# A change to a kernel

A Trainium2 kernel in raw Bass. Each change is traced through the code before it is run; then its result is given, and at the end why.

## The inputs

From the reference program:

~~~python
D_MODEL = 1024
BATCH = 1
SEQ = 512
DEPTH = 1
D_BRANCH = 512
N_BRANCHES = 3
EPS = 1e-6
GMLP_CHUNK = 128
GMLP_GROUPS = 4
GMLP_GDIM = D_BRANCH // GMLP_GROUPS
GLA_HEADS = 4
GLA_DK = D_BRANCH // 2 // GLA_HEADS
GLA_DV = D_BRANCH // GLA_HEADS
GLA_GATE_RANK = 16
GLA_GATE_TAU = 16.0
GLA_CHUNK = 64
DSA_HEADS = 4
DSA_HDIM = D_BRANCH // DSA_HEADS
DSA_IDX_HEADS = 4
DSA_IDX_DIM = 64
DSA_QBLOCK = 128
DSA_TOPK_MAX = 256
N_BUCKETS = 32
MAX_DISTANCE = 128
N_GROUPS = 4
EXPERTS_PER_GROUP = 4
N_EXPERTS = N_GROUPS * EXPERTS_PER_GROUP
D_EXPERT = 256
TOPK_IN_GROUP = 2
IN_SIZES = (
    D_BRANCH, D_BRANCH,
    GLA_HEADS * GLA_DK, GLA_HEADS * GLA_DK,
    GLA_HEADS * GLA_DV, GLA_HEADS * GLA_DV,
    GLA_GATE_RANK,
    DSA_HEADS * DSA_HDIM, DSA_HEADS * DSA_HDIM, DSA_HEADS * DSA_HDIM,
    DSA_IDX_HEADS * DSA_IDX_DIM, DSA_IDX_DIM, DSA_IDX_HEADS,
    N_BRANCHES * D_MODEL,
)
N_IN = sum(IN_SIZES)
MIX_WIDTH = D_MODEL
HEAD_DIM = 64
NSA_HEADS = 8
CONV_K = 3
def setup_inputs(seed=0):
    out = dict(first_inputs(seed))
    for name, value in second_inputs(seed + 1).items():
        if name != "x":
            out[name + "_2"] = value
    return out
def setup_inputs(seed=0):
    import zlib
    import numpy as np
    out = dict(_drawn_inputs(seed))
    spreads = {}
    factors = {'gmlp_ln_g': 5.03,
     'gmlp_ln_b': 32.152,
     'gmlp_b_s': 3.288,
     'gla_b_gate': 6.562,
     'gla_norm_g': 3.509,
     'dsa_qnorm_g': 8.0,
     'dsa_knorm_g': 8.0,
     'rel_bias': 2.714,
     'b_branch_gate': 4.902,
     'b_group': 49.258,
     'b_router': 55.357}
    for name, (base, spread) in spreads.items():
        noise = np.random.default_rng([zlib.crc32(name.encode()), seed]).standard_normal(out[name].shape)
        drawn = base * np.exp(spread * noise) if base else spread * noise
        out[name] = __import__('jax').numpy.asarray(drawn.astype(out[name].dtype))
    for name, factor in factors.items():
        out[name] = (out[name] * factor).astype(out[name].dtype)
    return out
~~~

## The kernel

This version passes the check below. Parts that the changes do not touch are left out, as marked.

~~~python
from contextlib import ExitStack
import numpy as np
import concourse.bass as bass
from concourse import mybir
from concourse.alu_op_type import AluOpType as ALU
ACT = mybir.ActivationFunctionType
F32 = mybir.dt.float32
F32R = mybir.dt.float32r
U32 = mybir.dt.uint32
AX = mybir.AxisListType
P = 128
S = 512
ST = S // P
D = 1024
KD = D // P
NEG = -1e30
NOT_ADMITTED = -3e38
PIECE = 16
RAW_SLOTS = 3
SPLIT_SLOTS = 2
# ... lines 21 to 24 left out
TOPK = 128
NCMP = S // 16 - 1
LEVELS = 8
# ... lines 28 to 38 left out
COL, NCOL = offsets(COLS)
ROW, NROW = offsets(ROWS)
CON, NCONST = offsets(CONST)
# ... lines 42 to 49 stand in the diff
NPIECES = sum(n for _, n in STREAM)
# ... lines 51 to 54 left out
SPLITS, NSPLITS = offsets({"h1": 8, "ya": 4, "yb": 4, "yc": 4, "merged": 8, "h2": 8,
# ... lines 56 to 58 left out
def build(nc, stream, xT, memT, cols_d, rows_d, const_d, wsT, gate2_d, relT, onehot, router_d,
          cw1_d, cw2_d, peT, out):
    ctx = ExitStack()
    with ctx:
        sems = {}
        def sem(name):
            if name not in sems:
                sems[name] = ctx.enter_context(nc.semaphore("s_" + name))
            return sems[name]
        def sb(name, shape, dt=F32):
            return ctx.enter_context(nc.sbuf_tensor("b_" + name, shape, dt))
        raw = sb("raw", [P, RAW_SLOTS, PIECE * P])
        whi = sb("whi", [P, SPLIT_SLOTS, PIECE * P], F32R)
        wlo = sb("wlo", [P, SPLIT_SLOTS, PIECE * P], F32R)
        hhi = sb("hhi", [P, KD, S], F32R)
        hlo = sb("hlo", [P, KD, S], F32R)
        ahi = sb("ahi", [P, KD, S], F32R)
        alo = sb("alo", [P, KD, S], F32R)
        X = sb("x", [P, KD, S])
        Y = sb("y", [P, KD, S])
        con = sb("con", [P, NCONST])
        cols = sb("cols", [P, NCOL])
        mod = sb("mod", [P, 48])
        cact = sb("cact", [P, 8])
# ... lines 83 to 92 left out
        def ar(off, n):
            assert off + n <= ARENA, (off, n)
            return arena[:, off:off + n]
        def tiles(ap, n):
            return ap.rearrange("p (a n) -> p a n", a=n)
        Xf = X[:, :, :].rearrange("p k s -> p (k s)")
        Yf = Y[:, :, :].rearrange("p k s -> p (k s)")
        ident = con[:, CON["ident"]:CON["ident"] + P]
        ones = con[:, CON["ones"]:CON["ones"] + P]
# ... lines 102 to 106 left out
        eps = cols[:, COL["eps"]:COL["eps"] + 1]
        def col(name, i=0, n=1):
            return cols[:, COL[name] + i:COL[name] + i + n]
        bn = small[:, 0:24].rearrange("p (c n) -> p c n", c=4)
        mv = small[:, 24:32].rearrange("p (c n) -> p c n", c=4)
        lnr = small[:, 32:36]
# ... lines 113 to 119 left out
        scol = small[:, 216:344]
# ... lines 121 to 127 stand in the diff
        gu_ = tiles(ar(2048, 2048), ST)
        wsm = tiles(ar(4096, 512), 4)
# ... lines 130 to 133 left out
        rg = tiles(Xf[:, 2048:4096], 4)
# ... lines 135 to 141 left out
        og = tiles(ar(0, 2048), 4)
# ... lines 143 to 150 stand in the diff
        eqm = Xf[:, 3072:3584]
        cum = Xf[:, 3584:4096]
# ... lines 153 to 158 stand in the diff
        kc2 = ar(0, 1024).rearrange("p (g t) -> p g t", g=2)
# ... lines 160 to 195 left out
        def mark(ins, *keys):
            marks[0] += 1
            ins.then_inc(sem("matmuls_done"), 1)
            for k in keys:
                done[k] = marks[0]
        jobs1 = [("dsa", T, h, T + 1, (T + 1) * P) for T in range(ST) for h in range(4)]
        jobs2 = []
        for T in range(ST):
# ... lines 204 to 215 left out
        def _(pe):
            def open_bank(key, frees):
                n = len(opened)
                if n >= BANKS:
                    pe.wait_ge(sem(opened[n - BANKS][0]), opened[n - BANKS][1])
                handed[frees] = handed.get(frees, 0) + 1
                opened.append((frees, handed[frees]))
                bank_of[key] = n % BANKS
                return ps[:, n % BANKS, :]
# ... lines 225 to 246 left out
            def linear(key, outs, nk, hi, lo, k0, frees, split_key=None, n=S):
                for m in outs:
                    o = open_bank((key, m), frees(m) if callable(frees) else frees)
                    for k in range(nk):
                        if split_key and m == outs[0]:
                            pe.wait_ge(sem("lo"), SPLITS[split_key] + k + 1)
                        slot, c = weight_tile()
                        ins = three(o[:, 0:n], whi[:, slot, c:c + P], wlo[:, slot, c:c + P],
                                    hi[:, k0 + k, 0:n], lo[:, k0 + k, 0:n], k == 0, k == nk - 1)
                        keys = [(key, m)] if k == nk - 1 else []
                        if here["tile"] == PIECE:
                            piece_over(ins, *keys)
                        elif keys:
                            mark(ins, *keys)
# ... lines 261 to 263 left out
            def linear_tokens(key, width, hi, lo, frees, split_key=None, nt=ST):
                per = PIECE * P // width
                o = [open_bank((key, t), frees) for t in range(nt)]
                for k0 in range(0, KD, per):
                    here["piece"] += 1
                    pe.wait_ge(sem("weights_split"), here["piece"] + 1)
                    slot = here["piece"] % SPLIT_SLOTS
                    for t in range(nt):
                        for k in range(k0, k0 + per):
                            if split_key and t == 0:
                                pe.wait_ge(sem("lo"), SPLITS[split_key] + k + 1)
# ... lines 275 to 283 left out
            def norm_sum(key, n, width=S):
                o = open_bank(key, "mean_square_read")
                for k in range(n):
                    pe.wait_ge(sem("squares"), len(squares) + 1)
                    ins = pe.matmul(o[:, 0:width], ones, sq[len(squares) % 2][:, 0:width],
                                    start=k == 0, stop=k == n - 1)
                    mark(ins, *([key] if k == n - 1 else []))
                    squares.append(marks[0])
            def mod_products(lo_, hi_):
                for n in range(lo_, hi_):
# ... lines 294 to 300 stand in the diff
            for i, (c0, n) in enumerate(((0, REV), (REV, 512), (REV + 512, 512))):
                o = open_bank(("vec", i), "vec_read")
# ... lines 303 to 305 left out
            norm_sum("sum_h1", KD)
# ... lines 307 to 314 stand in the diff
                o = open_bank(("z", a), "z_read")
                mark(pe.matmul(o[:, 0:S], g2[:, a * P:(a + 1) * P], misc[0:16, :], start=True, stop=True), ("z", a))
# ... lines 317 to 321 left out
            for g in range(4):
# ... lines 323 to 325 left out
                o = open_bank(("mix", g), "mix_read")
                for c in range(ST):
# ... lines 328 to 342 stand in the diff
            def level(lv):
                if lv < LEVELS - 1:
                    pe.wait_ge(sem("level_scaled"), 2 * (lv + 1))
                qk_q, qk_k = (qs, ksc) if lv < LEVELS - 1 else (qg, kg)
                for n in range(4):
                    o = open_bank(("level", lv, n), "level_read")
                    r = slice(64 * (n % 2), 64 * (n % 2) + 64)
                    for i in range(4):
                        cs = slice((2 * (n // 2) + i // 2) * P, (2 * (n // 2) + i // 2 + 1) * P)
# ... lines 352 to 360 stand in the diff
                for a in range(2):
# ... lines 362 to 373 left out
            pe.wait_ge(sem("level_read"), 4 * LEVELS)
            for h in range(4):
                r = slice(64 * (h % 2), 64 * (h % 2) + 64)
                o = open_bank(("og", h), "og_read")
                for c in range(ST):
# ... lines 379 to 381 left out
                    if c:
# ... lines 383 to 404 stand in the diff
                    if i < len(jobs):
# ... lines 406 to 434 left out
            pe.wait_ge(sem("rstd_used"), 1 + 4 + 8)
            attention(jobs1, "dsa", dsa_logits, dsa_values, lambda job: ("dsa_out", job[1]), "dsa_out_read")
# ... lines 437 to 452 stand in the diff
                ins = pe.transpose(o[0:16, T * P:(T + 1) * P], scol[:, T * 16:(T + 1) * 16], ident)
            mark(ins, "combT")
# ... lines 455 to 465 stand in the diff
            linear("kskw", range(2), KD, hhi, hlo, 0, "kskw_read")
# ... lines 467 to 537 left out
            pe.wait_ge(sem("lo"), SPLITS["nsa"] + 4)
# ... lines 539 to 560 left out
            pe.wait_ge(sem("lo"), SPLITS["mo"] + 2)
# ... lines 562 to 571 left out
        def bank(key, w=512):
            return ps[:, bank_of[key], 0:w]
        def finished(eng, key):
            eng.wait_ge(sem("matmuls_done"), done[key])
# ... lines 576 to 582 left out
                at += SIZE[k]
# ... lines 584 to 589 stand in the diff
                if wait:
                    act.wait_ge(sem(name), count[name])
            def squares_of(n, src, ready=None, width=S):
                for k in range(n):
                    i = count.get("squares", 0)
                    if i >= 2:
                        act.wait_ge(sem("matmuls_done"), squares[i - 2])
# ... lines 597 to 610 stand in the diff
                if ready:
                    act.wait_ge(sem(ready[0]), ready[1])
                else:
                    act.wait_ge(sem("unsplit"), UNSPLIT[key] + i + 1)
                if free:
                    finished(act, free)
                src = tmp[n % 2] if src is None else src
                if bias is None:
                    run(nc.scalar.activation(dst, src, ACT.Copy), "hi")
                else:
                    run(nc.scalar.activation(dst, src, ACT.Identity, bias=bias), "hi")
            def evacuate(key, dst, name, func=ACT.Copy, scale=1.0, bias=0.0, w=512, src=None):
                finished(act, key)
                src = bank(key, w) if src is None else src
                run(nc.scalar.activation(dst, src, func, scale=scale, bias=bias), name)
# ... lines 626 to 641 left out
            for T in range(ST):
                evacuate(("av", T), gv_[:, T, :], "gelu_v", ACT.Gelu_apprx_tanh)
            for m in range(4):
                evacuate(("au", m), gu_[:, m, :], "gelu_u", ACT.Gelu_apprx_tanh)
            for m in range(4):
                evacuate(("gqk", m), qg[:, m, :] if m < 2 else kg[:, m - 2, :], "gla_qk", scale=0.125 if m < 2 else 1.0)
            for m in range(4):
                finished(act, ("misc", m))
                evacuate(("misc", m), [iq[:, 0, :], iq[:, 1, :], ik, misc][m], "misc_read")
            act.wait_ge(sem("ln_stats"), 4)
            run(nc.scalar.activation(lnr, mv[:, :, 1], ACT.Ln, bias=eps), "ln_log", True)
            run(nc.scalar.activation(lnr, lnr, ACT.Exp, scale=-0.5), "ln_rstd")
            act.wait_ge(sem("lo"), SPLITS["h1"] + KD)
            for T in range(ST):
# ... lines 656 to 669 stand in the diff
                    evacuate((("gate", n), m), tmp[m % 2], "gate_read", ACT.Sigmoid, bias=col("b_gate", 8 * n + m))
            act.wait_ge(sem("lo"), SPLITS["ya"] + 4)
            act.wait_ge(sem("z_read"), 2)
# ... lines 673 to 685 stand in the diff
            act.wait_ge(sem("decay_diff"), LEVELS)
            run(nc.scalar.activation(edec, edec, ACT.Exp), "decay")
            act.wait_ge(sem("khat"), 1)
            for c in range(ST - 1):
# ... lines 690 to 720 stand in the diff
                        kind, T, h, nt, w = jobs[i]
# ... lines 722 to 746 left out
            def dsa_out(T):
                n = SPLITS["yc"] + T
                act.wait_ge(sem("lo"), n - 1)
# ... lines 750 to 756 left out
            act.wait_ge(sem("lo"), SPLITS["yc"] + 4)
# ... lines 758 to 769 left out
            for g in range(EXPERTS // EPG):
                for e in range(EPG * g, EPG * g + EPG):
                    for m in range(2):
                        if 2 * e + m >= 2:
                            act.wait_ge(sem("eu_read"), 2 * e + m - 1)
# ... lines 775 to 785 left out
            act.wait_ge(sem("lo"), SPLITS["n0"] + KD)
# ... lines 787 to 834 left out
            act.wait_ge(sem("lo"), SPLITS["conv"] + 4)
# ... lines 836 to 877 left out
            for g, nt in enumerate(FFN_TILES):
                for m in range(nt):
                    i = 2 * EXPERTS + n
                    if n < 2:
                        act.wait_ge(sem("eu_read"), 2 * EXPERTS)
# ... lines 883 to 891 left out
        def _(dve):
            count = {}
            def run(ins, name="step", wait=True):
                count[name] = count.get(name, 0) + 1
                ins.then_inc(sem("dve_" + name if name == "step" else name), 1)
                if wait:
                    dve.wait_ge(sem("dve_" + name if name == "step" else name), count[name])
            V = nc.vector
            def lo_of(key, i, dst, dst_hi, src=None, bias=None):
                n = SPLITS[key] + i
                assert n == count.get("lo", 0)
                dve.wait_ge(sem("hi"), n + 1)
# ... lines 904 to 906 left out
                    run(V.tensor_tensor(dst, src, hi32, ALU.subtract), "lo")
                else:
                    run(V.scalar_tensor_tensor(dst, src, bias, hi32, op0=ALU.add, op1=ALU.subtract), "lo")
# ... lines 910 to 917 left out
            def wait_rstd():
                count["norms"] = count.get("norms", 0) + 1
                dve.wait_ge(sem("rstd"), count["norms"])
            def normed(n, src, g, w=S):
                def produce(i, dst):
                    run(V.scalar_tensor_tensor(dst, src(i), g(i), rstd[:, 0:w], op0=ALU.mult, op1=ALU.mult),
                        "unsplit")
# ... lines 925 to 959 stand in the diff
                run(V.bn_aggr(mv[:, c, :], bn[:, c, :]), "ln_stats")
            dve.wait_ge(sem("ln_rstd"), 1)
            dve.wait_ge(sem("rows_in"), 16)
            for c in range(ST):
                v = gv_[:, c, :]
                run(V.tensor_scalar(v, v, mv[:, c, 0:1], lnr[:, c:c + 1], ALU.subtract, ALU.mult))
# ... lines 966 to 971 stand in the diff
                run(V.tensor_scalar(zb[:, a * S:(a + 1) * S], bank(("z", a)), col("gla_b", a), None, ALU.add), "z_read")
# ... lines 973 to 983 left out
            run(V.tensor_scalar(edec, edec, 1.0 / 16.0, None, ALU.mult))
# ... lines 985 to 996 stand in the diff
                            "merged_in" if n == 1 else "unsplit")
            def difference(lv):
                half = 1 << lv
# ... lines 1000 to 1002 left out
            difference(0)
# ... lines 1004 to 1010 stand in the diff
                if lv < LEVELS - 1:
                    dve.wait_ge(sem("decay"), lv + 1)
                    dve.wait_ge(sem("decay_lower"), lv + 1)
# ... lines 1014 to 1019 left out
                for n in range(4):
                    finished(dve, ("level", lv, n))
                    mask = levelmask[:, lv, :].bitcast(U32).unsqueeze(1).to_broadcast([P, 4, P])
# ... lines 1023 to 1028 stand in the diff
            run(V.tensor_tensor(edec.rearrange("p (n b) -> p n b", b=P), b_[:, :, P - 1:P].to_broadcast([P, 8, P]), b_,
                                ALU.subtract), "decay_diff")
            dve.wait_ge(sem("decay"), LEVELS + 1)
            run(V.tensor_tensor(flat(ksc), flat(kg), edec, ALU.mult), "khat")
            dve.wait_ge(sem("decay_last"), 1)
            for c in range(ST - 1):
# ... lines 1035 to 1037 left out
                else:
                    for a in range(2):
                        a_ = slice(a * P, (a + 1) * P)
                        run(V.scalar_tensor_tensor(state[:, c, a_], state[:, c - 1, a_], ebl[:, 4 * a + c:4 * a + c + 1],
                                                   bank(("upd", c), 256)[:, a_], op0=ALU.mult, op1=ALU.add),
# ... lines 1043 to 1052 stand in the diff
                for h in range(4):
                    finished(dve, ("idx", T, h))
                    dst = sc if h == 0 else work[:, 0:w]
                    run(V.tensor_scalar(dst, bank(("idx", T, h), w), 0.0, iwt[:, T, h:h + 1], ALU.max, ALU.mult),
                        "index_read")
# ... lines 1058 to 1087 stand in the diff
                def then():
                    dve.wait_ge(sem("dve_step"), count["step"])
# ... lines 1090 to 1140 left out
            def with_bias(bt, scale, o, pb, nt, sem_name):
# ... lines 1142 to 1151 left out
                dve.wait_ge(sem("dve_step"), count["step"])
# ... lines 1153 to 1158 left out
            def dsa_low(i):
# ... lines 1160 to 1165 left out
                lo_of("yc", T, alo[:, 0:4, ts], ahi[:, 0:4, ts], t4)
# ... lines 1167 to 1173 stand in the diff
            for k in range(KD):
                finished(dve, ("wout", k))
                run(V.scalar_tensor_tensor(X[:, k, :], bank(("wout", k)), mod[:, 16 + k:17 + k], X[:, k, :],
                                           op0=ALU.mult, op1=ALU.add), "wout_read")
            run(V.scalar_tensor_tensor(gain[:, :], mod[:, 32:40], 1.0, col("g2", 0, 8), op0=ALU.add, op1=ALU.mult))
            wait_rstd()
            split("h2", KD, normed(KD, lambda k: X[:, k, :], lambda k: gain[:, k:k + 1]), hhi, hlo,
                  bias=lambda k: mod[:, 24 + k:25 + k])
# ... lines 1182 to 1206 left out
            for g in range(4):
                dst = sel if g == 0 else t16
# ... lines 1209 to 1235 left out
            run(V.tensor_copy(combT, ps[0:16, bank_of["combT"], :]), "combT_read")
# ... lines 1237 to 1240 left out
                    dve.wait_ge(sem("silu_read"), 2 * e + m + 1)
                    run(V.tensor_tensor(dst, bank((("eu", e), m)), sil[m], ALU.mult), "eu_read")
                    dve.wait_ge(sem("comb_read"), e + 1)
# ... lines 1244 to 1313 left out
                    dve.wait_ge(sem("silu_read"), 2 * EXPERTS + n + 1)
# ... lines 1315 to 1340 left out
        def _(sp):
# ... lines 1342 to 1348 left out
            for i, kind in enumerate(KIND):
# ... lines 1350 to 1354 left out
                if i >= RAW_SLOTS:
                    sp.wait_ge(sem(slot_free[i - RAW_SLOTS][0]), slot_free[i - RAW_SLOTS][1])
                used[kind] += 1
                slot_free.append(("mod_used" if kind == "mod" else "weights_split", used[kind]))
                sp.dma_start(raw[:, i % RAW_SLOTS, :], stream[i]).then_inc(sem(f"raw_in{i % RAW_SLOTS}"), 16)
# ... lines 1360 to 1366 left out
def moving_tiles(w):
    k, n = w.shape
    return w.reshape(k // P, P, n // P, P).transpose(2, 0, 1, 3).reshape(-1, P, P)
def moving_rows(w):
    k, n = w.shape
    return w.reshape(k // P, P, n // P, P).transpose(0, 2, 1, 3).reshape(-1, P, P)
def constants():
# ... lines 1374 to 1383 left out
    lv = [(s >> (n + 1) == t >> (n + 1)) & ((s >> n) & 1 == 0) & ((t >> n) & 1 == 1) for n in range(7)] + [s == t]
# ... lines 1385 to 1398 left out
def layout(x):
# ... lines 1400 to 1402 left out
    cut = np.cumsum(sizes)[:-1]
# ... lines 1404 to 1420 stand in the diff
        p = []
# ... lines 1422 to 1477 left out
def kernel(**inputs):
# ... lines 1479 to 1483 left out
    for name in _ORDER:
        a = np.ascontiguousarray(laid[name])
        arrays[f"in_{name}"] = a
        args.append(nc.dram_tensor(f"in_{name}", a.shape, mybir.dt.from_np(a.dtype), kind="ExternalInput").ap())
    args.append(nc.dram_tensor("out_0", (P, KD, S), F32, kind="ExternalOutput").ap())
# ... lines 1489 to 1492 left out
~~~

## The check

Each version is built for the chip and then run in the instruction-level simulator with its race detector on. The run must end, and the outputs must be finite and agree with the reference within bounds. A version can fail by a data race, a semaphore race, a deadlock, NaN or inf, wrong values, a read of memory that it has not written, or a refusal by the build. The simulator fills memory that was never written with NaN and refuses most reads of bytes that still belong to an earlier tile.

## Change 1, to the kernel above

~~~diff
--- before.py
+++ after.py
@@ -42,8 +42,11 @@
 REV = 384
 FWD = 1024
 VEC = REV + FWD
-STREAM = ([("mod0", 8), ("av", 2), ("au", 2), ("gqk", 2), ("misc", 2), ("gv", 2), ("gr", 2),
-           ("merge0", 6), ("dq", 2), ("dk", 2), ("dv", 2), ("merge1", 6), ("mod1", 16), ("merge2", 6), ("wout", 4)]
+STREAM = ([(f"mod{n}", 2) for n in range(4)]
+          + [("av", 2), ("au", 2), ("mod4", 2), ("gqk0", 1), ("mod5", 2), ("gqk1", 1), ("mod6", 2), ("misc0", 1),
+             ("mod7", 2), ("misc1", 1), ("gv", 2), ("merge0", 6), ("gr", 2),
+             ("dq", 2), ("mod8", 2), ("dk0", 1), ("mod9", 2), ("dk1", 1), ("mod10", 2), ("dv0", 1), ("mod11", 2),
+             ("dv1", 1), ("merge1", 6), ("merge2", 6), ("wout", 4)]
           + [(f"moe{g}", 12) for g in range(4)]
           + [("kcvc", 1), ("kskw", 1), ("vsvw", 1), ("conv", 6), ("q", 2), ("gl", 1), ("wout2", 4),
              ("memk", 1), ("memv", 1), ("memq", 1), ("memo", 1), ("ffn0", 12), ("ffn1", 12), ("ffn2", 9)])
@@ -121,7 +124,7 @@
         sq = [ar(8704, 512), ar(9216, 512)]
         rstd = ar(9728, 512)
         tmp = [ar(10240, 512), ar(10752, 512)]
-        accmod = ar(8192, 512)
+        rstds = [rstd, ar(8192, 512)]
         vecs = arena[0:12, 0:VEC]
         ebl = stat[:, 0:8]
         gv_ = tiles(ar(0, 2048), ST)
@@ -143,8 +146,8 @@
         iq = tiles(ar(6656, 1024), 2)
         ik = ar(7680, 512)
         misc = ar(8192, 512)
-        dq = tiles(ar(0, 2048), 4)
-        dk = tiles(ar(2048, 2048), 4)
+        dq = tiles(ar(2048, 2048), 4)
+        dk = tiles(ar(0, 2048), 4)
         dv = tiles(Xf[:, 0:2048], ST)
         selmask = [None, ar(4096, 256), ar(4352, 384), ar(4736, 512)]
         work = ar(5248, 512)
@@ -153,6 +156,9 @@
         bt1 = tiles(Xf[:, 2048:3072], 4)
         p1 = [Xf[:, 3072:3584], Xf[:, 3584:4096], ar(6272, 512), ar(6784, 512)]
         pt1 = [ar(5248, 512), ar(5760, 512), ar(7296, 512)]
+        accs = [ar(8192, 512), ar(4096, 512), Xf[:, 3072:3584], Xf[:, 3584:4096]]
+        def accmod(n):
+            return accs[n % 2] if n < 4 else accs[2 + n % 2]
         combT = arena[0:16, 0:512]
         sil = [ar(512, 512), ar(1024, 512)]
         combs = [ar(1536, 512), ar(2048, 512)]
@@ -294,7 +300,7 @@
                     pe.wait_ge(sem("mod_used"), 2 * n + 2)
                     o = open_bank(("mod", n), "mod_read")
                     for m in range(4):
-                        ins = pe.matmul(o[:, m:m + 1], accmod[:, m * P:(m + 1) * P], ones[:, 0:1],
+                        ins = pe.matmul(o[:, m:m + 1], accmod(n)[:, m * P:(m + 1) * P], ones[:, 0:1],
                                         start=True, stop=True)
                     mark(ins, ("mod", n))
             pe.wait_ge(sem("tables_in"), 16 * 2)
@@ -307,8 +313,14 @@
             mod_products(0, 4)
             linear_tokens("av", 512, hhi, hlo, "gelu_v", "h1")
             linear("au", range(4), KD, hhi, hlo, 0, "gelu_u")
-            linear("gqk", range(4), KD, hhi, hlo, 0, "gla_qk")
-            linear("misc", range(4), KD, hhi, hlo, 0, "misc_read")
+            linear("gqk", range(2), KD, hhi, hlo, 0, "gla_qk")
+            mod_products(4, 5)
+            linear("gqk", range(2, 4), KD, hhi, hlo, 0, "gla_qk")
+            mod_products(5, 6)
+            linear("misc", range(2), KD, hhi, hlo, 0, "misc_read")
+            mod_products(6, 7)
+            linear("misc", range(2, 4), KD, hhi, hlo, 0, "misc_read")
+            mod_products(7, 8)
             pe.wait_ge(sem("misc_read"), 4)
             pe.wait_ge(sem("gate2_in"), 16)
             for a in range(2):
@@ -328,15 +340,19 @@
                     ins = pe.matmul(o[:, c * P:(c + 1) * P], gv_[:, c, g * P:(g + 1) * P], wsm[:, g, :],
                                     start=True, stop=True)
                 mark(ins, ("mix", g))
-            linear("gr", range(4), KD, hhi, hlo, 0, "gla_r")
-            def merge(n, hi, lo, k0, split_key):
+            def merge(n, hi, lo, k0, split_key, between=()):
+                step = dict(between)
                 for half in range(2):
                     m = 4 * half
-                    linear(("gate", n), range(m, m + 2), KD, hhi, hlo, 0, "gate_read")
+                    for i in (0, 2):
+                        linear(("gate", n), range(m + i, m + i + 2), KD, hhi, hlo, 0, "gate_read")
+                        if (half, i) in step:
+                            step[half, i]()
                     if half == 0:
                         pe.wait_ge(sem("lo"), SPLITS[split_key] + 4)
                     linear(("up", n), range(m, m + 4), 4, hi, lo, k0, "up_read")
-                    linear(("gate", n), range(m + 2, m + 4), KD, hhi, hlo, 0, "gate_read")
+                    if (half, 4) in step:
+                        step[half, 4]()
             def attn_of(h, c):
                 at_ = ((h % 2) * 8 + 2 * c + h // 2) * P
                 return attn[:, at_:at_ + P]
@@ -352,9 +368,13 @@
                         ins = pe.matmul(o[:, i * P:(i + 1) * P], qk_k[r, i % 2, cs], qk_q[r, i % 2, cs],
                                         start=True, stop=True)
                     mark(ins, ("level", lv, n))
-            merge(0, ahi, alo, 0, "ya")
-            for lv in range(LEVELS):
-                level(lv)
+            merge(0, ahi, alo, 0, "ya", {(0, 2): lambda: level(0), (0, 4): lambda: level(1), (1, 0): lambda: level(2),
+                                         (1, 2): lambda: level(3), (1, 4): lambda: level(4)})
+            linear("gr", range(2), KD, hhi, hlo, 0, "gla_r")
+            level(5)
+            linear("gr", range(2, 4), KD, hhi, hlo, 0, "gla_r")
+            level(6)
+            level(7)
             pe.wait_ge(sem("khat"), 1)
             for c in range(ST - 1):
                 o = open_bank(("khat", c), "ktok")
@@ -383,22 +403,27 @@
                         ins = pe.matmul(o[:, cs], state[r, c - 1, (h // 2) * P:(h // 2 + 1) * P],
                                         qs[r, h // 2, cs], start=False, stop=True)
                 mark(ins, ("og", h))
-            for h in range(4):
-                norm_sum(("sum_og", h), 1)
-            linear("dq", range(4), KD, hhi, hlo, 0, "dq_read")
-            linear("dk", range(4), KD, hhi, hlo, 0, "dk_read")
+            for a in range(2):
+                linear("dq", range(2 * a, 2 * a + 2), KD, hhi, hlo, 0, "dq_read")
+                for h in (2 * a, 2 * a + 1):
+                    norm_sum(("sum_og", h), 1)
+            linear("dk", range(2), KD, hhi, hlo, 0, "dk_read")
+            mod_products(8, 9)
+            linear("dk", range(2, 4), KD, hhi, hlo, 0, "dk_read")
+            mod_products(9, 10)
             linear_tokens("dv", 512, hhi, hlo, "dv_read")
+            mod_products(10, 12)
             for T in range(1, ST):
                 for h in range(4):
                     r = slice(64 * (h % 2), 64 * (h % 2) + 64)
                     o = open_bank(("idx", T, h), "index_read")
                     mark(pe.matmul(o[:, 0:(T + 1) * P], iq[r, h // 2, T * P:(T + 1) * P], ik[r, 0:(T + 1) * P],
                                    start=True, stop=True), ("idx", T, h))
-            for h in range(4):
+            def qk_norms(h):
                 norm_sum(("sum_dq", h), 1)
                 norm_sum(("sum_dk", h), 1)
-            merge(1, ahi, alo, 4, "yb")
-            mod_products(4, 12)
+            merge(1, ahi, alo, 4, "yb", {(0, 0): lambda: qk_norms(0), (0, 2): lambda: qk_norms(1),
+                                         (0, 4): lambda: qk_norms(2), (1, 0): lambda: qk_norms(3)})
             def attention(jobs, name, logits, values, out_key, out_open):
                 outs = {}
                 for i in range(len(jobs) + TLAG + 1):
@@ -437,16 +462,25 @@
             merge(2, ahi, alo, 0, "yc")
             linear("wout", range(KD), KD, hhi, hlo, 0, "wout_read", "merged")
             norm_sum("sum_h2", KD)
+            def expert_gate(e):
+                linear(("eg", e), range(2), KD, hhi, hlo, 0, "silu_read", "h2" if e == 0 else None)
+            def expert_up(e):
+                linear(("eu", e), range(2), KD, hhi, hlo, 0, "eu_read")
+            def expert_weight(e):
+                o = open_bank(("comb", e), "comb_read")
+                mark(pe.matmul(o[:, :], ident[0:16, e:e + 1].to_broadcast([16, P]), combT[:, :],
+                               start=True, stop=True), ("comb", e))
+            expert_gate(0)
             o = open_bank("router", "router_read")
             for T in range(ST):
                 for k in range(KD):
-                    if T == 0:
-                        pe.wait_ge(sem("lo"), SPLITS["h2"] + k + 1)
                     for part in (hhi, hlo):
                         ins = pe.matmul(o[:, T * 32:T * 32 + 20], part[:, k, T * P:(T + 1) * P].bitcast(F32),
                                         router[:, k, :], start=k == 0 and part is hhi,
                                         stop=k == KD - 1 and part is hlo)
             mark(ins, "router")
+            expert_up(0)
+            expert_gate(1)
             pe.wait_ge(sem("combined"), 1)
             o = open_bank("combT", "combT_read")
             for T in range(ST):
@@ -455,11 +489,11 @@
             pe.wait_ge(sem("combT_read"), 1)
             for g in range(EXPERTS // EPG):
                 for e in range(EPG * g, EPG * g + EPG):
-                    linear(("eg", e), range(2), KD, hhi, hlo, 0, "silu_read")
-                    linear(("eu", e), range(2), KD, hhi, hlo, 0, "eu_read")
-                    o = open_bank(("comb", e), "comb_read")
-                    mark(pe.matmul(o[:, :], ident[0:16, e:e + 1].to_broadcast([16, P]), combT[:, :],
-                                   start=True, stop=True), ("comb", e))
+                    if e > 1:
+                        expert_gate(e)
+                    if e > 0:
+                        expert_up(e)
+                    expert_weight(e)
                 linear(("ed", g), range(KD), KD, ahi, alo, 0, "ed_read", f"moe{g}")
             norm_sum("sum_n0", KD)
             linear("kcvc", range(2), KD, hhi, hlo, 0, "kcvc_read", "n0")
@@ -584,6 +618,7 @@
         @block.scalar
         def _(act):
             count = {}
+            slots = []
             def run(ins, name, wait=False):
                 count[name] = count.get(name, 0) + 1
                 ins.then_inc(sem(name), 1)
@@ -597,14 +632,17 @@
                     if ready:
                         act.wait_ge(sem(ready[0]), ready[1] + k)
                     run(nc.scalar.activation(sq[i % 2][:, 0:width], src(k), ACT.Square), "squares")
-            def rstd_of(key, dim, width=S):
+            def rstd_of(key, dim, width=S, slot=0):
                 n = count.get("rstd", 0)
                 finished(act, key)
-                if n:
-                    act.wait_ge(sem("rstd_used"), n)
-                run(nc.scalar.activation(rstd[:, 0:width], bank(key, width), ACT.Ln, bias=eps, scale=1.0 / dim),
+                last_use = n if slots[-1:] == [slot] else n - 1
+                slots.append(slot)
+                if last_use > 0:
+                    act.wait_ge(sem("rstd_used"), last_use)
+                dst = rstds[slot][:, 0:width]
+                run(nc.scalar.activation(dst, bank(key, width), ACT.Ln, bias=eps, scale=1.0 / dim),
                     "mean_square_read", True)
-                run(nc.scalar.activation(rstd[:, 0:width], rstd[:, 0:width], ACT.Exp, scale=-0.5), "rstd")
+                run(nc.scalar.activation(dst, dst, ACT.Exp, scale=-0.5), "rstd")
             def hi_of(key, i, dst, src=None, bias=None, ready=None, free=None):
                 n = SPLITS[key] + i
                 assert n == count.get("hi", 0), (key, i, count.get("hi"))
@@ -656,14 +694,13 @@
                 evacuate(("gv", T), vg[:, T, :], "gla_v")
             for g in range(4):
                 hi_of("ya", g, ahi[:, g, :])
-            for m in range(4):
-                evacuate(("gr", m), rg[:, m, :], "gla_r", ACT.Silu)
             def gates(n, ms):
                 for m in ms:
+                    if n == 0:
+                        evacuate((("gate", n), m), Y[:, m, :], "gate_read", ACT.Sigmoid, bias=col("b_gate", m))
+                        continue
                     if m >= 2:
-                        if n == 0:
-                            act.wait_ge(sem("up_read"), 8 * n + m - 1)
-                        elif n == 1:
+                        if n == 1:
                             act.wait_ge(sem("merged_in"), m - 1)
                         else:
                             act.wait_ge(sem("unsplit"), UNSPLIT["merged"] + m - 1)
@@ -673,13 +710,27 @@
             run(nc.scalar.activation(edec, ar(8704, 1024), ACT.Abs), "softplus", True)
             run(nc.scalar.activation(edec, edec, ACT.Exp, scale=-1.0), "softplus", True)
             run(nc.scalar.activation(edec, edec, ACT.Ln, bias=ones[:, 0:1]), "softplus")
-            gates(0, range(KD))
-            for lv in range(LEVELS - 1):
+            def decay(lv):
                 act.wait_ge(sem("decay_diff"), lv + 1)
                 half = 1 << lv
                 e = edec.rearrange("p (n b) -> p n b", b=2 * half)
                 run(nc.scalar.activation(e[:, :, 0:half], e[:, :, 0:half], ACT.Exp, scale=-1.0), "decay_lower")
                 run(nc.scalar.activation(e[:, :, half:2 * half], e[:, :, half:2 * half], ACT.Exp), "decay")
+            gates(0, range(2))
+            decay(0)
+            gates(0, range(2, 4))
+            decay(1)
+            decay(2)
+            gates(0, range(4, 6))
+            decay(3)
+            gates(0, range(6, 8))
+            decay(4)
+            decay(5)
+            for m in range(2):
+                evacuate(("gr", m), rg[:, m, :], "gla_r", ACT.Silu)
+            decay(6)
+            for m in range(2, 4):
+                evacuate(("gr", m), rg[:, m, :], "gla_r", ACT.Silu)
             act.wait_ge(sem("level_scaled"), 2 * (LEVELS - 1))
             run(nc.scalar.activation(ebl, bcum.rearrange("p (n b) -> p n b", b=P)[:, :, P - 1], ACT.Exp), "decay_last")
             run(nc.scalar.activation(edec, bcum, ACT.Exp), "decay")
@@ -690,31 +741,44 @@
                 evacuate(("khat", c), ktok[:, c, :], "ktok", w=256)
             for h in range(4):
                 evacuate(("og", h), og[:, h, :], "og_read")
-            for h in range(4):
-                finished(act, ("og", 3))
-                act.wait_ge(sem("og_read"), h + 1)
-                squares_of(1, lambda k: og[:, h, :])
-                rstd_of(("sum_og", h), P)
-                hi_of("yb", h, ahi[:, 4 + h, :])
+            finished(act, ("og", 3))
+            for a in range(2):
+                act.wait_ge(sem("og_read"), 4)
+                squares_of(2, lambda k: og[:, 2 * a + k, :])
+                for m in (2 * a, 2 * a + 1):
+                    evacuate(("dq", m), dq[:, m, :], "dq_read")
+                for h in (2 * a, 2 * a + 1):
+                    rstd_of(("sum_og", h), P, slot=h % 2)
+                    hi_of("yb", h, ahi[:, 4 + h, :])
             act.wait_ge(sem("lo"), SPLITS["yb"] + 4)
             act.wait_ge(sem("near_out"), 16)
             for h in range(4):
                 src = bass.AP(tensor=near_d.tensor, offset=near_d.offset + h * P * REV + 127, ap=[[REV - 1, P], [1, 256]])
                 act.dma_start(bt1[:, h, :], src).then_inc(sem("bias1_in"), 16)
             for m in range(4):
-                evacuate(("dq", m), dq[:, m, :], "dq_read")
-            for m in range(4):
                 evacuate(("dk", m), dk[:, m, :], "dk_read")
             for T in range(ST):
                 evacuate(("dv", T), dv[:, T, :], "dv_read")
-            for h in range(4):
-                act.wait_ge(sem("dq_read"), h + 1)
-                act.wait_ge(sem("dk_read"), h + 1)
+            act.wait_ge(sem("dq_read"), 4)
+            act.wait_ge(sem("dk_read"), 4)
+            def qk_squares(h):
                 squares_of(1, lambda k: dq[:, h, :])
-                rstd_of(("sum_dq", h), P)
                 squares_of(1, lambda k: dk[:, h, :])
-                rstd_of(("sum_dk", h), P)
-            gates(1, range(KD))
+            def qk_rstds(h):
+                rstd_of(("sum_dq", h), P, slot=0)
+                rstd_of(("sum_dk", h), P, slot=1)
+            qk_squares(0)
+            gates(1, range(2))
+            qk_rstds(0)
+            qk_squares(1)
+            qk_rstds(1)
+            qk_squares(2)
+            gates(1, range(2, 4))
+            qk_rstds(2)
+            qk_squares(3)
+            gates(1, range(4, 6))
+            qk_rstds(3)
+            gates(1, range(6, 8))
             def attention(jobs, name, out_of):
                 for i in range(len(jobs) + TLAG + 2):
                     if i < len(jobs):
@@ -925,35 +989,42 @@
                     if i == n - 1:
                         run(V.memset(small[:, 360:361], 0.0), "rstd_used")
                 return produce
-            def modulation(lo_, hi_, pieces):
-                for n in range(lo_, hi_):
-                    if n:
-                        finished(dve, ("mod", n - 1))
-                    for half in range(2):
-                        i = pieces[2 * (n - lo_) + half]
-                        dve.wait_ge(sem(f"raw_in{i % RAW_SLOTS}"), 16 * (i // RAW_SLOTS + 1))
-                        for k in range(4):
-                            w_ = raw[:, i % RAW_SLOTS, k * 512:(k + 1) * 512]
-                            c_ = cact[:, 4 * half + k:4 * half + k + 1]
-                            name = "mod_used" if k == 3 else "step"
-                            if half == 0 and k == 0:
-                                run(V.tensor_scalar(accmod, w_, c_, None, ALU.mult), name)
-                            else:
-                                run(V.scalar_tensor_tensor(accmod, w_, c_, accmod, op0=ALU.mult, op1=ALU.add), name)
-                    finished(dve, ("mod", n))
-                    run(V.tensor_tensor(mod[:, 4 * n:4 * n + 4], bank(("mod", n), 4), col("b_mod", 4 * n, 4), ALU.add),
-                        "mod_read")
             first = {}
             for i, (name, n) in enumerate(STREAM):
                 first[name] = sum(x for _, x in STREAM[:i])
+            def mod_sum(n):
+                if n >= 2:
+                    finished(dve, ("mod", n - 2))
+                acc = accmod(n)
+                for half in range(2):
+                    i = first[f"mod{n}"] + half
+                    dve.wait_ge(sem(f"raw_in{i % RAW_SLOTS}"), 16 * (i // RAW_SLOTS + 1))
+                    for k in range(4):
+                        w_ = raw[:, i % RAW_SLOTS, k * 512:(k + 1) * 512]
+                        c_ = cact[:, 4 * half + k:4 * half + k + 1]
+                        name = "mod_used" if k == 3 else "step"
+                        if half == 0 and k == 0:
+                            run(V.tensor_scalar(acc, w_, c_, None, ALU.mult), name)
+                        else:
+                            run(V.scalar_tensor_tensor(acc, w_, c_, acc, op0=ALU.mult, op1=ALU.add), name)
+            def mod_read(n):
+                finished(dve, ("mod", n))
+                run(V.tensor_tensor(mod[:, 4 * n:4 * n + 4], bank(("mod", n), 4), col("b_mod", 4 * n, 4), ALU.add),
+                    "mod_read")
             dve.wait_ge(sem("c_act"), 1)
-            modulation(0, 4, range(first["mod0"], first["mod0"] + 8))
+            for n in range(4):
+                mod_sum(n)
+                if n:
+                    mod_read(n - 1)
+            mod_read(3)
             run(V.scalar_tensor_tensor(gain[:, :], mod[:, 8:16], 1.0, col("g1", 0, 8), op0=ALU.add, op1=ALU.mult))
             wait_rstd()
             split("h1", KD, normed(KD, lambda k: X[:, k, :], lambda k: gain[:, k:k + 1]), hhi, hlo,
                   bias=lambda k: mod[:, k:k + 1])
             dve.wait_ge(sem("ws_in"), 16)
             run(V.tensor_tensor(wsm, wsm, causal.unsqueeze(1).to_broadcast([P, 4, P]), ALU.mult), "spatial_masked")
+            mod_sum(4)
+            mod_sum(5)
             for c in range(ST):
                 dve.wait_ge(sem("gelu_v"), c + 1)
                 run(V.bn_stats(bn[:, c, :], gv_[:, c, :]))
@@ -966,6 +1037,12 @@
                 run(V.tensor_tensor(v, v, rows[:, ROW["ln_g"]:ROW["ln_g"] + 512], ALU.mult))
                 run(V.tensor_tensor(v, v, rows[:, ROW["ln_b"]:ROW["ln_b"] + 512], ALU.add), "ln_done")
             run(V.tensor_copy(scol[:, 0:20], rows[:, ROW["b_router"]:ROW["b_router"] + 20]))
+            mod_read(4)
+            mod_sum(6)
+            mod_read(5)
+            mod_sum(7)
+            mod_read(6)
+            mod_read(7)
             zb = ar(8704, 1024)
             for a in range(2):
                 finished(dve, ("z", a))
@@ -985,12 +1062,12 @@
             for n in range(8):
                 c_ = slice(n * P, (n + 1) * P)
                 run(V.tensor_tensor_scan(bcum[:, c_], ones, edec[:, c_], 0.0, ALU.mult, ALU.add), wait=n == 7)
-            def ups(n):
-                for m in range(KD):
+            def ups(n, ms):
+                for m in ms:
                     finished(dve, (("up", n), m))
                     dve.wait_ge(sem("gate_read"), 8 * n + m + 1)
                     if n == 0:
-                        run(V.tensor_tensor(Y[:, m, :], bank((("up", n), m)), tmp[m % 2], ALU.mult), "up_read")
+                        run(V.tensor_tensor(Y[:, m, :], bank((("up", n), m)), Y[:, m, :], ALU.mult), "up_read")
                     else:
                         run(V.tensor_tensor(tmp[m % 2], bank((("up", n), m)), tmp[m % 2], ALU.mult), "up_read")
                         run(V.tensor_tensor(Y[:, m, :], Y[:, m, :], tmp[m % 2], ALU.add),
@@ -1004,7 +1081,6 @@
             finished(dve, "iw")
             run(V.memset(attn, 0.0))
             dve.wait_ge(sem("gla_qk"), 4)
-            ups(0)
             def flat(t):
                 return t.rearrange("p a t -> p (a t)")
             for lv in range(LEVELS):
@@ -1023,6 +1099,8 @@
                     at_ = (n % 2) * 1024 + (n // 2) * 512
                     run(V.copy_predicated(attn[:, at_:at_ + 512].rearrange("p (h t) -> p h t", h=4), mask,
                                           tiles(bank(("level", lv, n)), 4)), "level_read")
+                if lv in (0, 3):
+                    ups(0, range(4) if lv == 0 else range(4, 8))
             dve.wait_ge(sem("decay"), LEVELS)
             run(V.tensor_tensor(flat(qs), flat(qg), edec, ALU.mult))
             b_ = bcum.rearrange("p (n b) -> p n b", b=P)
@@ -1043,10 +1121,19 @@
                             "state" if a else "step")
             def gla_out(h, dst):
                 wait_rstd()
-                run(V.scalar_tensor_tensor(dst, og[:, h, :], col("gla_g"), rstd, op0=ALU.mult, op1=ALU.mult), "rstd_used")
+                run(V.scalar_tensor_tensor(dst, og[:, h, :], col("gla_g"), rstds[h % 2], op0=ALU.mult, op1=ALU.mult),
+                    "rstd_used")
                 dve.wait_ge(sem("gla_r"), h + 1)
                 run(V.tensor_tensor(dst, dst, rg[:, h, :], ALU.mult), "unsplit")
             split("yb", 4, gla_out, ahi, alo, 4)
+            mod_sum(8)
+            mod_sum(9)
+            mod_read(8)
+            mod_sum(10)
+            mod_read(9)
+            mod_sum(11)
+            mod_read(10)
+            mod_read(11)
             for T in range(1, ST):
                 w = (T + 1) * P
                 sc = selmask[T]
@@ -1058,30 +1145,46 @@
                     if h:
                         run(V.tensor_tensor(sc, sc, work[:, 0:w], ALU.add))
                 run(V.tensor_tensor(sc[:, T * P:w], sc[:, T * P:w], noadm, ALU.add))
-            for h in range(4):
-                for t, g in ((dq, "qn"), (dk, "kn")):
+            def qk_normed(h):
+                for t, g, r_ in ((dq, "qn", rstds[0]), (dk, "kn", rstds[1])):
                     wait_rstd()
-                    run(V.scalar_tensor_tensor(t[:, h, :], t[:, h, :], col(g), rstd, op0=ALU.mult, op1=ALU.mult),
+                    run(V.scalar_tensor_tensor(t[:, h, :], t[:, h, :], col(g), r_, op0=ALU.mult, op1=ALU.mult),
                         "rstd_used")
-            for T in range(1, ST):
-                w = (T + 1) * P
-                sc, wk, eq_, cu = selmask[T], work[:, 0:w], eqm[:, 0:w], cum[:, 0:w]
-                for r in range(TOPK // 8):
+            def largest(T, rounds):
+                sc, wk = selmask[T], work[:, 0:(T + 1) * P]
+                for r in rounds:
                     run(V.max(max8, wk if r else sc))
                     if r < TOPK // 8 - 1:
                         run(V.match_replace(wk, max8, wk if r else sc, -3.4e38))
+            def select(T):
+                w = (T + 1) * P
+                sc, wk, eq_, cu = selmask[T], work[:, 0:w], eqm[:, 0:w], cum[:, 0:w]
                 thr = max8[:, 7:8]
                 run(V.tensor_scalar(wk, sc, thr, None, ALU.is_gt))
                 run(V.tensor_reduce(cnt, wk, AX.X, ALU.add))
                 run(V.tensor_scalar(cnt, cnt, -1.0, float(TOPK), ALU.mult, ALU.add))
                 run(V.tensor_scalar(eq_, sc, thr, None, ALU.is_equal))
-                run(V.tensor_tensor_scan(cu, eq_, eq_, 0.0, ALU.bypass, ALU.add) if False else
-                    V.tensor_tensor_scan(cu, ones[:, 0:1].to_broadcast([P, w]), eq_, 0.0, ALU.mult, ALU.add))
+                run(V.tensor_tensor_scan(cu, ones[:, 0:1].to_broadcast([P, w]), eq_, 0.0, ALU.mult, ALU.add))
                 run(V.scalar_tensor_tensor(eq_, cu, cnt, eq_, op0=ALU.is_le, op1=ALU.mult))
                 run(V.tensor_tensor(wk, wk, eq_, ALU.add))
                 run(V.tensor_scalar(sc, wk, -1.0, -NEG, ALU.add, ALU.mult))
-            ups(1)
-            modulation(4, 12, range(first["mod1"], first["mod1"] + 16))
+            rounds = TOPK // 8
+            largest(1, range(rounds))
+            select(1)
+            qk_normed(0)
+            largest(2, range(5))
+            qk_normed(1)
+            largest(2, range(5, 10))
+            ups(1, range(4))
+            qk_normed(2)
+            largest(2, range(10, rounds))
+            select(2)
+            largest(3, range(6))
+            qk_normed(3)
+            largest(3, range(6, 12))
+            ups(1, range(4, 8))
+            largest(3, range(12, rounds))
+            select(3)
             def attention(jobs, name, bias_of, gate_of=None, after=None):
                 ring = probs[name]
                 exp_done = name + ("_logits_read" if name == "mem" else "_exp")
@@ -1167,7 +1270,7 @@
             attention(jobs1, "dsa", dsa_bias, after=dsa_low)
             dsa_low(17)
             dsa_low(21)
-            ups(2)
+            ups(2, range(KD))
             for k in range(KD):
                 lo_of("merged", k, hlo[:, k, :], hhi[:, k, :], Y[:, k, :])
             dve.wait_ge(sem("x_in"), 32)
@@ -1404,17 +1507,17 @@
     a_u, a_v, gq, gk, gv, gr, ga, dq, dk, dv, iq, ik, iw, gates = np.split(z["w_in"], cut, axis=1)
     misc = np.concatenate([iq, ik, ik, ga, iw, np.zeros((D, P - 20), np.float32)], 1)
     parts = {}
-    wm = moving_rows(z["w_mod"][:, :0]) if False else None
-    mods = [moving_rows(z["w_mod"][:, n * 512:(n + 1) * 512]) for n in range(12)]
-    parts["mod0"], parts["mod1"] = mods[:4], mods[4:]
+    for n in range(12):
+        parts[f"mod{n}"] = [moving_rows(z["w_mod"][:, n * 512:(n + 1) * 512])]
     parts["av"], parts["au"] = [moving_rows(a_v)], [moving_tiles(a_u)]
-    parts["gqk"] = [moving_tiles(gq), moving_tiles(gk)]
-    parts["misc"] = [moving_tiles(misc)]
     parts["gv"], parts["gr"] = [moving_rows(gv)], [moving_tiles(gr)]
-    parts["dq"], parts["dk"], parts["dv"] = [moving_tiles(dq)], [moving_tiles(dk)], [moving_rows(dv)]
+    parts["dq"] = [moving_tiles(dq)]
+    for name, w in (("gqk", moving_tiles(np.concatenate([gq, gk], 1))), ("misc", moving_tiles(misc)),
+                    ("dk", moving_tiles(dk)), ("dv", moving_rows(dv))):
+        parts[name + "0"], parts[name + "1"] = [w[:PIECE]], [w[PIECE:]]
     for n in range(3):
         g, u = moving_tiles(gates[:, n * D:(n + 1) * D]), moving_tiles(z["w_branch"][n])
-        parts[f"merge{n}"] = [g[0:16], u[0:16], g[16:32], g[32:48], u[16:32], g[48:64]]
+        parts[f"merge{n}"] = [g[0:32], u[0:16], g[32:64], u[16:32]]
     parts["wout"] = [moving_tiles(z["w_out"])]
     for g in range(4):
         es = range(4 * g, 4 * g + 4)
~~~

### Trace

1. Diff, in order.
- STREAM: mod weights become mod0..mod11, two pieces each, interleaved with av, au, gqk0/1, misc0/1, dk0/1 and dv0/1. merge0 moves ahead of gr.
- Buffers: `rstds` adds ar(8192,512). dq and dk swap places. `accmod(n)` picks ar(8192), ar(4096) for n<4 and the two 512-column halves of Xf[3072:4096] for n>=4.
- PE: mod products 4 to 7 go between the halves of gqk and misc. merge gets `between` hooks for levels and qk norms. gr, dq, dk and the og norms are reordered. mod products 8 to 11 move before the index matmuls. Expert 0 and half of expert 1 are hoisted around the router.
- ACT: two rstd slots, gates of branch 0 into Y, `decay(lv)` interleaved with gates, gr evacuation late, og/dq and qk norms reordered.
- DVE: `mod_sum`/`mod_read` spread out, `ups(n, ms)` split, top-k rounds interleaved.
- layout: parts renamed and regrouped to match.

2. Piece order against PE use. Without the mod pieces the stream is av 2, au 2, gqk0, gqk1, misc0, misc1, gv 2, merge0 6, gr 2, dq 2, dk0, dk1, dv0, dv1, merge1. PE: av, au, gqk(0,1) = 2 outs x 8 k = 16 tiles = one piece, gqk(2,3), misc(0,1), misc(2,3). In merge: gate 0-1, gate 2-3, up 0-3 (4x4=16), gate 4-5, 6-7, up 4-7; layout gives `[g[0:32], u[0:16], g[32:64], u[16:32]]`. These agree. The gv linear call lies in left-out lines.

3. accmod reuse. `if n >= 2: finished(dve, ("mod", n - 2))` guards the write of the buffer that product n-2 read, so alternate buffers are covered. For n=4 and 5 the target is Xf[3072:4096], x itself; the h1 split on DVE has already read it and each DVE run waits on its own semaphore. rg[2] and rg[3] share those bytes, but ACT writes them only after `finished(act, ("gr", m))`, and gr follows product 7 in PE order. Closed.

4. accs[1] = ar(4096,512) is also `wsm`. mod_sum(1) and mod_sum(3) write it, while a DMA fills wsm before `dve.wait_ge(sem("ws_in"), 16)`. Is that DMA held until product 3 has been read? The line that issues it is left out, and the diff adds no wait to it. This stays an open race risk, not a proven one.

5. mod products 4 to 7, with semaphore values. PE, in order:
`linear("gqk", range(2), ...)`, `mod_products(4, 5)`, `linear("gqk", range(2, 4), ...)`, `mod_products(5, 6)`, `linear("misc", range(2), ...)`, `mod_products(6, 7)`, `linear("misc", range(2, 4), ...)`, `mod_products(7, 8)`.
Each product starts with `pe.wait_ge(sem("mod_used"), 2 * n + 2)`: n=4 needs 10, n=5 needs 12, n=6 needs 14, n=7 needs 16.
Each mod_sum raises mod_used twice (k == 3 in each half). mod_sum(0..3) gives 8; mod_sum(4) and mod_sum(5), right after `spatial_masked`, give 12. So products 4 and 5 can go.
Can mod_sum(5) itself block? Its pieces follow gqk0 and wait for slots freed by au1 and mod4, which PE, the splitter and DVE reach without it. It completes.

6. Who brings mod_used to 14? Only `mod_sum(6)`. On DVE it stands after `mod_read(4)`, which stands after the layer norm loop and the scol copy. That loop is preceded by `dve.wait_ge(sem("ln_rstd"), 1)`. So 14 requires ln_rstd = 1.

7. Who raises ln_rstd? ACT, printed without a gap: gelu_v for four T, gelu_u for four m, gla_qk for four m, then
`for m in range(4): finished(act, ("misc", m)); evacuate(("misc", m), ...)`, then `act.wait_ge(sem("ln_stats"), 4)`, then the Ln, then the Exp that increments `ln_rstd`.
ACT's stream is in order, so ln_rstd = 1 needs done[("misc", 2)] and done[("misc", 3)] on matmuls_done. PE issues those matmuls in `linear("misc", range(2, 4), ...)`, after `mod_products(6, 7)`.

8. Does the cycle close? PE waits for mod_used >= 14 before misc 2. ACT waits for misc 2 before the Ln and Exp. DVE waits for ln_rstd >= 1 before mod_sum(6). mod_used stands at 12.
- Could another increment reach 14? mod_used comes only from mod_sum's `name = "mod_used" if k == 3`, and sums 7 to 11 are later still.
- Could ACT run the Exp earlier? The hunk list does not touch those ACT lines, and the only `ln_rstd` increment printed is after the misc loop.
- Could PE pass misc 2 first? Its stream is in order; the reordering the Trainium skill describes for TensorE is only LDWEIGHTS pulled ahead of matmuls, not a passed semaphore wait.
Before the change, misc had none of mod products 4 to 11 in front of it (they came after merge 1), so the misc-then-norm order on ACT was harmless. Now it is a three-engine cycle, on every schedule.

9. Remaining places, briefly.
- Level banks: if BANKS is 8, PE opens L0, up0-3, L1, L2, L3, up4-7, L4, the order in which DVE frees them. decay(2) precedes gates 4-5 on ACT, and L2 follows gates 4-5 on PE; DVE's lv 1 work does not need gates 4-5. No cycle seen.
- rstd: with alternate slots the wait is for n-1 uses, which covers the use two before; with the same slot it is n. Sound.
- squares: PE takes og0..3, then dq0, dk0, and so on; ACT makes them in that order.
- Experts: PE takes eg0, eu0, eg1, eu1, eg2, in the per-expert order; eg0 now carries the `"h2"` split waits that the router lost.

10. Weighing. The cycle of steps 5 to 8 rests only on printed lines and holds whatever the timing. The wsm overlap of step 4 would come sooner in time if its DMA is unguarded, but the issuing line is unseen. The forecast is a hang: PE on mod_used >= 14, ACT on misc 2, DVE on ln_rstd.

Verdict before the run: it deadlocks (chance of passing: 2 in 100).

### Result

The version failed with a data race.

~~~text
RaceCondition: Single-core race (core 0)
WRITE(b_arena) without proper synchronization with prior op WRITE(b_arena) that updates s_ws_in to 16, but this WRITE only waited on s_ws_in >= 0. The prior op is SDMA packets on HWDGE queue of SP (qSPDynamicHW) engines 0,1,2,3,4,5,6,7,8,9,10,11,12,13,14,15 (#9 on engine 0).
Prior Instruction I-15232 :  SP DMACopy out=[dt.float32@b_arena_set+4096:[[11264, 128], [1, 512]]] in=[dt.float32@in_wsT_set:[[512, 128], [1, 512]]] queue=qSPDynamicHW mode=Copy oob_is_err=True cce_op=AluOpType.bypass single_packet=False ant_dge_precooked=True  update:S[s_ws_in]+=16
Current Instruction I-11077 : DVE TensorScalarPtr wait:S[s_raw_in2]>=16 out=[dt.float32@b_arena_set+4096:[[11264, 128], [1, 512]]] in=[dt.float32@b_raw_set+4096:[[6144, 128], [1, 512]], dt.float32@b_cact_set:[[8, 128], [1, 1]]] op0=AluOpType.mult reverse0=False op1=AluOpType.bypass reverse1=False apply_transpose=False is_tensor_scalar_addr=False is_scalar_tensor_tensor=False is_tensor_tensor_scan=False negate_second_output=False  update:S[s_dve_step]++1
~~~

## Trying a fix

Step 4 names this overlap: `accs[1]`, `ar(4096, 512)`, is `wsm`, the target of the SP DMA that raises `s_ws_in` to 16. The DVE write waits on `s_raw_in2` at 16, piece 2, hence `mod_sum(1)`. Early sums need bytes outside `wsm`; `ar(8192, 512)` served before. Steps 5 to 8's cycle needs mending too.

~~~diff
--- before.py
+++ after.py
@@ -157,7 +157,7 @@
         p1 = [Xf[:, 3072:3584], Xf[:, 3584:4096], ar(6272, 512), ar(6784, 512)]
         pt1 = [ar(5248, 512), ar(5760, 512), ar(7296, 512)]
-        accs = [ar(8192, 512), ar(4096, 512), Xf[:, 3072:3584], Xf[:, 3584:4096]]
+        accs = [ar(8192, 512), Xf[:, 3072:3584], Xf[:, 3584:4096]]
         def accmod(n):
-            return accs[n % 2] if n < 4 else accs[2 + n % 2]
+            return accs[0] if n < 4 else accs[1 + n % 2]
         combT = arena[0:16, 0:512]
         sil = [ar(512, 512), ar(1024, 512)]
@@ -994,6 +994,7 @@
                 first[name] = sum(x for _, x in STREAM[:i])
             def mod_sum(n):
-                if n >= 2:
-                    finished(dve, ("mod", n - 2))
+                lag = 1 if n < 4 else 2
+                if n >= lag:
+                    finished(dve, ("mod", n - lag))
                 acc = accmod(n)
                 for half in range(2):
@@ -1030,4 +1031,8 @@
                 run(V.bn_stats(bn[:, c, :], gv_[:, c, :]))
                 run(V.bn_aggr(mv[:, c, :], bn[:, c, :]), "ln_stats")
+            mod_read(4)
+            mod_sum(6)
+            mod_read(5)
+            mod_sum(7)
             dve.wait_ge(sem("ln_rstd"), 1)
             dve.wait_ge(sem("rows_in"), 16)
@@ -1038,8 +1043,4 @@
                 run(V.tensor_tensor(v, v, rows[:, ROW["ln_b"]:ROW["ln_b"] + 512], ALU.add), "ln_done")
             run(V.tensor_copy(scol[:, 0:20], rows[:, ROW["b_router"]:ROW["b_router"] + 20]))
-            mod_read(4)
-            mod_sum(6)
-            mod_read(5)
-            mod_sum(7)
             mod_read(6)
             mod_read(7)
~~~

Sums 0 to 3 share `ar(8192, 512)`, each waiting for the preceding product, so `wsm` is untouched. Sums 6 and 7 now precede the `ln_rstd` wait, bringing `mod_used` to 16 without `misc` 2 or 3; `mod_read(4)` also frees its bank for `misc` 3. Products 4 and 5 need only earlier pieces and gelu evacuations. Buffer overlaps in left-out lines, such as the new place of `dq`, remain the chief risk, but passing is likelier than not. Chance of passing: 77 in 100.

The patched version passed the check.

The pass confirms that the patched version runs clean in the check; it was not run on a chip. It cures the overlap with `wsm` but gives up the alternating accumulators for n < 4. In the forecast, "each waiting for the preceding product" is false for sum 0: `if n >= lag` skips it. That `mod_read(4)` frees the bank for `misc` 3 supposes eight banks. The try's "Early sums need bytes outside `wsm`" is too strict: holding the DMA until product 3 has read its sum would also order the writes. Moving ACT's Ln and Exp ahead of the misc loop would also open the cycle. The pass does not show that the DVE moves were needed.

## Why change 1 failed

The deciding rule comes from the message and the Trainium skill's DMA page together: a DMA's data is known to have landed only once its full increment of 16 has arrived, and another engine must be ordered against the DMA to rely on that. DVE's only printed wait on `ws_in` follows `mod_sum(3)` and the h1 split. Before the change, `accmod` was `ar(8192, 512)`, clear of `wsm`.

A chip would be exposed too: weights landing first are overwritten by the sum, and a DMA landing during the sum spoils the modulation. Not run.

The trace in hindsight. Step 4 found the right pair and then left it as "an open race risk, not a proven one", and step 10 ranked a later hang above it. It allowed that an unseen hold on the DMA might protect the bytes. The printed code argued against that: before the change no printed user touched `ar(4096, 512)` ahead of `wsm`, so the DMA likely had no reason to wait for mod products, and the diff added none.

The cycle of steps 5 to 8 survives a recount, but no run showed it: the race came first, and the patched version does not have it, since `mod_sum(6)` and `mod_sum(7)` now stand before the wait on `ln_rstd`. Step 10's error was the ranking: `mod_sum(1)` is issued long before that cycle can close.

To carry over. When a change moves a scratch buffer onto bytes that a DMA fills, look for a wait on that DMA's semaphore before the new writer, or for a hold on the DMA until the scratch data has been read. If the writer stands ahead of the only printed wait and neither a hold nor anything else that orders it after the DMA is to be found, rank the race ahead of any later hang.
